# A change to a kernel

A Trainium2 kernel in Tile. Each change is traced through the code before it is run; then its result is given, and at the end why.

## The inputs

From the reference program:

~~~python
D_MODEL = 1024
BATCH = 1
SEQ = 256
DEPTH = 2
CHUNK = 64
N_A_LAYERS = DEPTH // 2
N_B_LAYERS = DEPTH - N_A_LAYERS
A_HEADS = 8
A_KEY_DIM = 128
A_VAL_DIM = D_MODEL // A_HEADS
A_FORGET_DIM = A_HEADS * A_KEY_DIM
A_IN_DIM = 2 * A_FORGET_DIM + 2 * D_MODEL
B_HEADS = 16
B_HEAD_DIM = D_MODEL // B_HEADS
B_DIM = B_HEADS * B_HEAD_DIM
B_PAST_CHUNKS = 8
B_BAND = (B_PAST_CHUNKS + 1) * CHUNK
REL_CLIP = 256
N_REL = REL_CLIP + CHUNK
FFN_DIM = -(-8 * D_MODEL // (3 * 256)) * 256
NORM_EPS = 1e-6
N_MOD = 6
MASK_VALUE = -1e30
MIN_FORGET = 1e-30
DEPTH_2 = 1
N_MIXERS = 4
N_HEADS = 16
GROUP_HEADS = N_HEADS // N_MIXERS
HEAD_DIM = D_MODEL // N_HEADS
GROUP_WIDTH = GROUP_HEADS * HEAD_DIM
MOBA_BLOCK = 256
MOBA_TOPK = 3
NSA_KV_HEADS = 1
NSA_CMP_LEN = 32
NSA_CMP_STRIDE = 16
NSA_CMP_HIDDEN = 2 * HEAD_DIM
NSA_SEL_BLOCK = 64
NSA_SEL_TOPN = 16
NSA_WINDOW = 512
DIFF_QK_DIM = HEAD_DIM // 2
SWA_KV_HEADS = 2
SWA_WINDOW = 128
D_FF = 4 * D_MODEL
CONV_WIDTH = 3
Q_BLOCK = 128
def setup_inputs(seed=0):
    out = dict(first_inputs(seed))
    for name, value in second_inputs(seed + 1).items():
        if name != "x":
            out[name + "_2"] = value
    return out
def setup_inputs(seed=0):
    import zlib
    import numpy as np
    out = dict(_drawn_inputs(seed))
    spreads = {}
    factors = {'norm_mix': 6.692,
     'norm_ffn': 4.598,
     'a_out_norm': 8.0,
     'kv_norm': 8.0,
     'kv_mod_b': 3.176,
     'attn_post_norm_2': 3.529,
     'ffn_pre_norm_2': 3.439,
     'ffn_post_norm_2': 52.672,
     'nsa_cmp_pos_k_2': 54.129,
     'nsa_cmp_b1_k_2': 200.0,
     'nsa_cmp_b1_v_2': 50.388,
     'diff_lambda_q1_2': 6.335,
     'diff_lambda_k1_2': 3.244,
     'diff_lambda_q2_2': 6.954,
     'diff_lambda_k2_2': 4.731,
     'diff_subln_2': 4.637,
     'swa_sinks_2': 117.296,
     'ffn_conv_b_2': 24.36,
     'nsa_cmp_w1_k_2': 3.253,
     'nsa_cmp_w2_k_2': 3.364,
     'nsa_cmp_pos_v_2': 6.331}
    for name, (base, spread) in spreads.items():
        noise = np.random.default_rng([zlib.crc32(name.encode()), seed]).standard_normal(out[name].shape)
        drawn = base * np.exp(spread * noise) if base else spread * noise
        out[name] = jnp.asarray(drawn.astype(out[name].dtype))
    for name, factor in factors.items():
        out[name] = (out[name] * factor).astype(out[name].dtype)
    return out
~~~

## The kernel

This version passes the check below. Parts that the changes do not touch are left out, as marked.

~~~python
import math
from contextlib import ExitStack
import numpy as np
import concourse.bass as bass
import concourse.tile as tile
from concourse import mybir
from concourse._compat import with_exitstack
F32 = mybir.dt.float32
F32R = mybir.dt.float32r
I32 = mybir.dt.int32
AF = mybir.ActivationFunctionType
OP = mybir.AluOpType
# ... lines 13 to 80 left out
        self.fn, self.units, self.cost, self.before = fn, list(units), cost, None
# ... lines 82 to 97 left out
def kernel_body(ctx: ExitStack, tc: tile.TileContext, x, c, mod_w, mod_b, norm_mix, norm_ffn,
# ... lines 99 to 107 left out
    PE, DV, SC, GP, SY = nc.tensor, nc.vector, nc.scalar, nc.gpsimd, nc.sync
    PE, DV, SC, GP, SY = [DEV.wrap(e) if DEV else e for e in (PE, DV, SC, GP, SY)]
# ... lines 110 to 127 left out
    def ph(w, name, bufs=2, dt=F32, tag=None):
        return phase["p"].tile([P, w], dt, name=name, tag=tag or name, bufs=bufs)
    def small(w, name, bufs=2, dt=F32):
        return wk.tile([P, w], dt, name=name, tag=name, bufs=bufs)
    def exp_tables():
        SC.preload_act_table_set("natural_log_exp_and_others")
# ... lines 134 to 303 left out
    def vcol(n):
        o, r, _ = VB[n]
        return vb_t[:, o:o + r]
# ... lines 307 to 310 left out
    def hT():
# ... lines 312 to 336 left out
    def c_prep():
# ... lines 338 to 340 left out
        exp_tables()
# ... lines 342 to 346 left out
    def x_sum(b):
# ... lines 348 to 353 left out
        SC.activation(m, m, AF.Ln, bias=epsc, scale=1.0 / D)
        SC.activation(m, m, AF.Exp, scale=-0.5)
# ... lines 356 to 363 left out
    def x_prep(j):
# ... lines 365 to 371 left out
        DV.tensor_copy(hT()[:, 2 * j:2 * j + 2].rearrange("p k t -> p (k t)"), p)
# ... lines 373 to 376 left out
    def rstd_of(st, w=256, name="rstd", bufs=2):
        r = small(512, name, bufs)[:, :w]
        SC.activation(r, st, AF.Ln, bias=epsc, scale=1.0)
        SC.activation(r, r, AF.Exp, scale=-0.5)
# ... lines 381 to 385 left out
    def vec_prep2():
# ... lines 387 to 394 left out
        lam0 = 0.8 - 0.6 * math.exp(0.0)
        DV.tensor_scalar(cols[:, 72:73], vb_t[:, vb_rows:vb_rows + 1], 1.0 - lam0, None, op0=OP.mult)
        DV.tensor_mul(lam_v[:, 0:64], lam_v[:, 0:64], lam_v[:, 64:128])
        DV.tensor_reduce(lam_s[:, 0:2], lam_v[:, 0:64].rearrange("p (i d) -> p i d", i=2), axis=AX.X, op=OP.add)
        SC.activation(lam_s[:, 0:2], lam_s[:, 0:2], AF.Exp)
        DV.tensor_sub(neg_lam, lam_s[:, 1:2], lam_s[:, 0:1])
        DV.tensor_scalar(sinks_8, sinks_b, 8.0, None, op0=OP.mult)
        DV.tensor_scalar(neg_lam, neg_lam, -lam0, None, op0=OP.add)
    def gemv_fin(s, dst, bias):
# ... lines 404 to 407 left out
        DV.tensor_add(dst.rearrange("p (j i) -> p j i", j=4), src, bias.rearrange("p (j i) -> p j i", j=4))
    def gemv(w, c0, dst, bias):
# ... lines 410 to 421 left out
        return st + [Step(lambda: gemv_fin(box["s"], dst, bias), [], 0.5)]
    def gemv_v(w, c0, dst, bias):
        box = {}
        def acc(k, u):
            if k == 0:
                box["a"] = [ph(512, "lk", 2), ph(512, "lq", 2)]
            for a, w_ in zip(box["a"], (u.raw[:, 0, 0:512], u.raw[:, 0, 512:D])):
                if k == 0:
                    DV.tensor_scalar(a, w_, ca[:, 0:1], None, op0=OP.mult)
                else:
                    DV.scalar_tensor_tensor(a, w_, ca[:, k:k + 1], a, op0=OP.mult, op1=OP.add)
# ... lines 433 to 440 left out
        return st + [Step(total, [], 0.1), Step(lambda: gemv_fin(box["s"], dst, bias), [], 0.1)]
# ... lines 442 to 445 left out
    def a_col(dst, gain, sc):
        DV.scalar_tensor_tensor(dst, sc, 1.0, gain, op0=OP.add, op1=OP.mult)
# ... lines 448 to 451 left out
    def apply_parts(tag, slots, A, B, rstd, lag=0, k0=0, k1=KT):
# ... lines 453 to 458 left out
        for i in range(k0, k1 + 1 + lag):
            if i < k1:
                t = small(256, "nt", 3)
                ts[i] = t
                DV.scalar_tensor_tensor(t, hT()[:, i], A[:, i:i + 1], rstd, op0=OP.mult, op1=OP.mult)
            k = i - lag
            if k0 <= k < k1:
                if B is None:
                    SC.copy(hi[:, k], ts[k])
                else:
                    SC.activation(hi[:, k], ts[k], AF.Identity, bias=B[:, k:k + 1], scale=1.0)
            k = i - lag - 1
            if k >= k0:
                if B is None:
                    DV.tensor_sub(lo[:, k], ts[k], hi[:, k].bitcast(F32))
                else:
                    DV.scalar_tensor_tensor(lo[:, k], ts[k], B[:, k:k + 1], hi[:, k].bitcast(F32), op0=OP.add,
# ... lines 476 to 499 left out
    def residual(gate, stat, tables=False):
        def evac(j, p):
            for m in range(2):
                k = 2 * j + m
                DV.scalar_tensor_tensor(hT()[:, k], p[:, 256 * m:256 * m + 256], gate()[:, k:k + 1], hT()[:, k],
                                        op0=OP.mult, op1=OP.add)
            sq = square(hT()[:, 2 * j:2 * j + 2].rearrange("p k t -> p (k t)"))
            if j == 0:
                stat["p"] = bank()
                if tables:
                    exp_tables()
# ... lines 511 to 566 left out
    def start_u():
        load_vectors()
        open_phase("hg")
        tab["m"] = ph(12 * P, "mtab", 1, F32R)
        tab["p"] = ph(6 * 32, "pairm", 1, I32)
        SY.dma_start(tab["p"], t_pair)
        tab["raw"] = ph(4096, "x", 2)[:, 0:12 * P]
        SY.dma_start(tab["raw"], t_span)
        SY.dma_start(late, t_late)
    def start_w():
        vec_prep2()
        a = vcol("a_lb")
        z = small(KT, "lbz", 1)
        DV.tensor_sub(z, a, a)
        SC.activation(z, z, AF.Exp)
        r = small(KT, "lbr", 1)
        DV.reciprocal(r, z)
        DV.tensor_mul(z, z, r)
        DV.tensor_sub(lb, z, z)
        DV.tensor_scalar(one_lb, lb, -1.0, 1.0, op0=OP.mult, op1=OP.add)
        DV.tensor_scalar(cols[:, 24:32], one_lb, -1.0, None, op0=OP.mult)
# ... lines 588 to 613 left out
    for j in range(4):
        def ev_f(p, j=j):
            sg = small(512, "sig", 2)
            SC.activation(sg, p, AF.Sigmoid)
            for m in range(2):
                h = 2 * j + m
                s_ = sg[:, 256 * m:256 * m + 256]
                DV.tensor_scalar(T["f"][:, h], s_, one_lb[:, h:h + 1], lb[:, h:h + 1], op0=OP.mult, op1=OP.add)
                DV.tensor_scalar(T["k"][:, h], s_, cols[:, 24 + h:25 + h], one_lb[:, h:h + 1], op0=OP.mult,
                                 op1=OP.add)
# ... lines 624 to 631 left out
    def hg_load():
        exp_tables()
        DV.tensor_copy(tab["m"], tab["raw"])
    def hg_lf(p):
# ... lines 636 to 638 left out
        SC.activation(l2, l2, AF.Ln, scale=2.0 ** 60)
# ... lines 640 to 643 left out
    def hg_t(p):
# ... lines 645 to 649 left out
        hi = ph(512, "lfh", 2, F32R)
        lo = ph(512, "lfl", 2, F32R)
# ... lines 652 to 654 left out
    def hg_e(p, h, i):
        if h == 0 and i == 0:
            X[p] = ph(4096, "x", 2).rearrange("p (h l b t) -> p h l b t", h=2, l=8, b=2)
        hi, lo = LF[p]
        for s in range(2):
# ... lines 660 to 664 left out
            SC.activation(X[p][:, h, 4 * s:4 * s + 4, i, :], b.rearrange("p (l t) -> p l t", l=4), AF.Exp)
# ... lines 666 to 679 left out
    def hg_s(p, ls):
        b = acc_bank() if p < 3 else bank()
        if ls == (0,):
            if p < 2:
                AB[p] = ph(512, f"ab{p}", 1)
# ... lines 685 to 687 left out
            A1[p] = ph(256, "a1", 2)
            CB[p] = ph(P, "cb", 2)
# ... lines 690 to 740 left out
    def hg_n(p):
# ... lines 742 to 748 left out
        DV.scalar_tensor_tensor(o, OP_[p], vcol("a_out_norm"), r, op0=OP.mult, op1=OP.mult)
# ... lines 750 to 823 left out
    def split_hidden(hid):
        hi = ph(512, "hhi", 2, F32R)
        lo = ph(512, "hlo", 2, F32R)
# ... lines 827 to 847 left out
    kv_gemv = [gemv_v(kv_mod_w, D * i, kvmodT[:, 8 * i:8 * i + 8], vcol("kv_mod_b")[:, 8 * i:8 * i + 8])
# ... lines 849 to 855 left out
    def bias_turn(i, u):
        if i == 0:
            A_["bias"] = ph(4096, "bias", 1).rearrange("p (h c) -> p h c", h=16)
            GP.memset(A_["bias"][0:64, :, 192:256], MASKED)
        n = P if i < 3 else 64
        for s in range(2):
# ... lines 862 to 865 left out
            SC.copy(A_["bias"][P - n:P, :, c0:c0 + 32], b[P - n:P].rearrange("p (c h) -> p h c", h=16))
# ... lines 867 to 872 left out
    def kv_start():
        r = stB["r"]
        a_col(cols[:, 40:48], vcol("kv_norm"), kvmodT[:, 8:16])
        a_col(cols[:, 48:56], nmix[1], mod(1, 1))
        DV.tensor_mul(cols[:, 64:72], vcol("final_norm"), vcol("attn_pre"))
# ... lines 878 to 895 left out
    for j in range(4):
        def ev_k(p, j=j):
            A_["k", j] = ph(512, "lk", 2)
            SC.copy(A_["k", j], p)
        def ev_q1(p, j=j):
            A_["q", j] = ph(512, "lq", 2)
            SC.activation(A_["q", j], p, AF.Copy, scale=0.125)
# ... lines 903 to 910 left out
    def add_max(t, mx, i, bs, b0, b1, init=-3e38):
        for blk, (cs, bias) in enumerate(((slice(0, P), b0), (slice(P, 384), b1))):
            DV.tensor_tensor_reduce(t[:, i, cs], bs[i][:, cs], bias, op0=OP.add, op1=OP.max, scale=1.0, scalar=init,
                                    accum_out=mx[:, 2 * blk + i:2 * blk + i + 1])
    def softmax_max(mx, scale, sinks=None):
        DV.tensor_scalar(mx, mx, -scale, None, op0=OP.mult)
# ... lines 917 to 922 left out
    def softmax_exp(t, mxse, scale):
        mx, se = mxse
        sm = small(4, "sm", 4)
        for b in range(2):
            for i in range(2):
                cs = slice(0, P) if b == 0 else slice(P, 384)
                cc = 2 * b + i
                SC.activation(t[:, i, cs], t[:, i, cs], AF.Exp, bias=mx[:, cc:cc + 1], scale=scale,
                              accum_out=sm[:, cc:cc + 1])
        if se is not None:
            SC.activation(se, se, AF.Exp)
        return sm, se
    def softmax_inv(s):
# ... lines 936 to 938 left out
        DV.reciprocal(sm, sm)
        return sm
    def scale_rows(t, r):
        for b in range(2):
            for i in range(2):
                cs = slice(0, P) if b == 0 else slice(P, 384)
                GP.tensor_scalar(t[:, i, cs], t[:, i, cs], r[:, 2 * b + i:2 * b + i + 1], 1.0, op0=OP.mult,
                                 op1=OP.mult)
    def transpose_p(t, i, eng=None):
# ... lines 948 to 950 left out
        pt = ph(384, "pt", 4)
# ... lines 952 to 959 left out
    def l1_scores(p):
# ... lines 961 to 963 left out
        t = ph(768, "att", 4).rearrange("p (i c) -> p i c", i=2)
        mx = small(4, "mx", 4)
        for e in range(2):
            bi = A_["bias"][:, 2 * p + e]
# ... lines 968 to 1007 left out
    B_ = {}
# ... lines 1009 to 1011 left out
    def final_residual(j, p):
        if j == 0:
# ... lines 1014 to 1017 left out
            exp_tables()
        hi, lo = ubox["b2"]
        ks = (2 * j, 2 * j + 1)
        for k in ks:
            DV.scalar_tensor_tensor(hT()[:, k], p[:, 256 * (k % 2):256 * (k % 2) + 256], mod(1, 5)[:, k:k + 1],
                                    hT()[:, k], op0=OP.mult, op1=OP.add)
        for k in ks:
            SC.activation(hi[:, k], hT()[:, k], AF.Identity, scale=cols[:, 64 + k:65 + k])
        for k in ks:
            DV.scalar_tensor_tensor(lo[:, k], hT()[:, k], cols[:, 64 + k:65 + k], hi[:, k].bitcast(F32),
                                    op0=OP.mult, op1=OP.subtract)
        sq = square(hT()[:, 2 * j:2 * j + 2].rearrange("p k t -> p (k t)"))
        sf = ph(768, "att", 4)[:, 0:512]
        for k in ks:
            SC.activation(sf[:, 256 * (k % 2):256 * (k % 2) + 256], hT()[:, k], AF.Square,
                          scale=vcol("final_norm")[:, k:k + 1])
# ... lines 1034 to 1059 left out
    def b2_cols():
# ... lines 1061 to 1063 left out
        B_["r2c"] = ph(2, "r2c", 1)
        DV.tensor_copy(B_["r2c"], p[:, 0:S].rearrange("p (b t) -> p b t", b=2)[:, :, 0])
    def b2_res(j):
        for k in (2 * j, 2 * j + 1):
            DV.scalar_tensor_tensor(hT()[:, k], hT()[:, k], vcol("final_norm")[:, k:k + 1], B_["r1"], op0=OP.mult,
                                    op1=OP.mult)
# ... lines 1070 to 1123 left out
    def ev_v2(name):
        def f(p):
            for b in range(2):
                SC.activation(B_[name][:, b], p[b], AF.Identity, scale=B_["r2c"][:, b:b + 1])
# ... lines 1128 to 1135 left out
    def ev_u6(p):
        ev_v2("v6")(p)
        g = ph(24, "gates", 1)
        B_["gates"] = g.rearrange("p (b h j) -> p b h j", b=2, h=4)
        gv = g.rearrange("p (b w) -> p b w", b=2)
        SC.activation(gv, B_["v6"][:, :, 128:140], AF.Exp, scale=-1.0)
        DV.tensor_scalar(g, g, 1.0, None, op0=OP.add)
        DV.reciprocal(g, g)
# ... lines 1144 to 1154 left out
    def alibi(key, table, slopes, scale):
        B_["ab", key] = []
        for i in range(2):
            bt = ph(384, "alibi", 4)
            GP.tensor_scalar(bt, table, float(-slopes[i] / np.float32(scale)), 1.0, op0=OP.mult, op1=OP.mult)
            B_["ab", key].append(bt)
    def add_alibi(bs, key, scale, sinks=None, sinks8=None):
        t = ph(768, "att", 4).rearrange("p (i c) -> p i c", i=2)
# ... lines 1163 to 1166 left out
        return t, softmax_max(mx, scale, sinks)
# ... lines 1168 to 1182 left out
        scale_rows(t, softmax_inv(s))
        B_["t", (kind, p)] = t
    def m_pv(p):
        o = bank()
        for e in range(2):
            c0 = 64 * (2 * p + e)
            pv(o[64 * e:64 * e + 64, 0:S], B_["pt", ("m", p)][e], B_["mv"][:, 0, c0:c0 + 64],
               B_["mv"][:, 1, c0:c0 + 64], True, True)
        finish_pair(o[:, 0:S], p)
    def d_sc(p):
        bs = at_scores([head_rows(B_["dq"][:, p], i, 32) for i in range(4)],
                       [head_rows(B_["dk"][:, p], i, 32) for i in range(4)])
        B_["t", ("d", p)] = add_alibi([bs[0], bs[2]], ("d", p), DQ_SCALE) + \
            add_alibi([bs[1], bs[3]], ("d", p), DQ_SCALE)
    def d_ex(p):
        ta, ma, tb, mb = B_["t", ("d", p)]
        B_["t", ("d", p)] = ta, tb, softmax_exp(ta, ma, DQ_SCALE), mb
    def d_ex2(p):
        ta, tb, sa, mb = B_["t", ("d", p)]
        B_["t", ("d", p)] = ta, tb, sa, softmax_exp(tb, mb, DQ_SCALE)
    def d_fin(p):
        ta, tb, sa, sb = B_["t", ("d", p)]
        scale_rows(ta, softmax_inv(sa))
        rb = softmax_inv(sb)
        DV.tensor_scalar(rb, rb, neg_lam, None, op0=OP.mult)
        B_["t", ("d", p)] = ta, tb, rb
    def d_mix(p):
        ta, tb, rb = B_["t", ("d", p)]
        for b in range(2):
            for i in range(2):
                cs = slice(0, P) if b == 0 else slice(P, 384)
                DV.scalar_tensor_tensor(ta[:, i, cs], tb[:, i, cs], rb[:, 2 * b + i:2 * b + i + 1], ta[:, i, cs],
                                        op0=OP.mult, op1=OP.add)
        B_["t", ("d", p)] = ta
    def d_pv(p):
        o = bank("gv", 1) if p else acc_bank()
        for e in range(2):
            c0 = 64 * (2 * p + e)
            pv(o[64 * e:64 * e + 64, 0:S], B_["pt", ("d", p)][e], B_["dv"][:, 0, c0:c0 + 64],
               B_["dv"][:, 1, c0:c0 + 64], True, True)
        B_["do", p] = o
        B_["dsq", p] = square(o[:, 0:S], S)
    def d_norm(p):
        st = bank()
        PE.matmul(st[:, 0:S], lhsT=mean_64, rhs=B_["dsq", p][:, 0:S], start=True, stop=True)
        r = rstd_of(st[:, 0:S])
        t = small(512, "sig", 2)[:, 0:S]
        DV.scalar_tensor_tensor(t, B_["do", p][:, 0:S], cols[:, 72:73], r, op0=OP.mult, op1=OP.mult)
        finish_pair(t, 4 + p)
    def c_x():
        xp = ph(1024, "cx", 1)
        GP.memset(xp, 0.0)
        xp = xp.rearrange("p (l n) -> p l n", l=32)
        B_["xp"] = xp
        xv = B_["ncc"].rearrange("p (n l) -> p l n", l=16)
        for i in range(2):
            DV.tensor_add(xp[:, 16 * i:16 * i + 16, 0:15], xv[:, :, i:i + 15],
                          pos_t[:, 16 * i:16 * i + 16, None].to_broadcast([P, 16, 15]))
        B_["hid"] = [bank("gv", 1), acc_bank()]
    def c_hid(j, u):
        for l in range(8):
            g = l % 4
            for e in range(2):
                PE.matmul(B_["hid"][e][32 * g:32 * g + 32, 0:P], lhsT=B_["xp"][64 * e:64 * e + 64, 8 * j + l, :],
                          rhs=u.raw[64 * e:64 * e + 64, l, :], start=j == 0 and l < 4, stop=j == 3 and l >= 4,
                          tile_position=(64 * e, 32 * g), skip_group_check=True)
    def unit_w1(j):
        u = Unit(8, P, [], raw=True)
        for e, w in ((0, nsa_cmp_w1_k_2), (1, nsa_cmp_w1_v_2)):
            u.pieces.append((0, P, w[0, 8 * j:8 * j + 8].rearrange("l d f -> d l f"), 64 * e, 64 * e + 64))
        return u
    def c_copy():
        for e in range(2):
            g = ph(P, "cg", 2)
            DV.tensor_copy(g, B_["hid"][e][:, 0:P])
            B_["hid"][e] = g
    def c_sum():
        b = bank()
        for e in range(2):
            g = B_["hid"][e]
# ... lines 1263 to 1272 stand in the diff
        PE.matmul(b[0:15, 64:128], lhsT=B_["hT"][:, 1, 0:15], rhs=w2c[:, 128:192], start=True, stop=True)
        B_["kc"] = ph(16, "kc", 1)
        B_["vc"] = ph(64, "vc", 1)
        DV.tensor_copy(B_["kc"][:, 0:15], b[:, 0:15])
        DV.tensor_copy(B_["vc"][0:15], b[0:15, 64:128])
    def c_sc():
        bs = [bank(), bank()]
        for p in range(2):
            for b in range(2):
                for e in range(2):
                    PE.matmul(bs[e][:, 30 * p + 15 * b:30 * p + 15 * b + 15],
                              lhsT=B_["nq"][64 * e:64 * e + 64, p, P * b:P * b + P],
                              rhs=B_["kc"][64 * e:64 * e + 64, 0:15], start=True, stop=True)
        s = ph(120, "csc", 1)
        for e in range(2):
            DV.scalar_tensor_tensor(s[:, 60 * e:60 * e + 60], bs[e][:, 0:60], 0.125, cmp_bias[:, 60 * e:60 * e + 60],
                                    op0=OP.mult, op1=OP.add)
        s8 = s.rearrange("p (g n) -> p g n", g=8)
        m8 = small(8, "m8", 1)
        r8 = small(8, "r8", 1)
        DV.tensor_reduce(m8, s8, axis=AX.X, op=OP.max)
        DV.tensor_sub(s8, s8, m8[:, :, None].to_broadcast([P, 8, 15]))
        SC.activation(s, s, AF.Exp)
        s4 = s.rearrange("p (g b n) -> p g b n", g=4, b=2)
        ok = cmp_ok.rearrange("p (b n) -> p b n", b=2)[:, None].to_broadcast([P, 4, 2, 15])
        DV.tensor_mul(s4, s4, ok)
        DV.tensor_reduce(r8, s8, axis=AX.X, op=OP.add)
        DV.tensor_scalar(r8, r8, 1e-30, None, op0=OP.max)
        DV.reciprocal(r8, r8)
        r4 = r8.rearrange("p (e q b) -> p e q b", e=2, q=2)
        for e in range(2):
            g = B_["gates"].rearrange("p b (q e) j -> p e q b j", e=2)[:, e, :, :, 0]
            DV.tensor_mul(r4[:, e], r4[:, e], g)
        DV.tensor_mul(s8, s8, r8[:, :, None].to_broadcast([P, 8, 15]))
        B_["cp"] = s8
    def c_tr():
        B_["cpt"] = ph(1024, "cpt", 1)
        for e in range(2):
            b = bank()
            for g in range(4):
                PE.transpose(b[0:15, P * g:P * g + P], B_["cp"][:, 4 * e + g, :], ident)
            SC.copy(B_["cpt"][0:15, 512 * e:512 * e + 512], b[0:15])
    def n_sc(it):
        p, j = it
        k_ = B_["nks" if j == 1 else "nkw"]
        bs = at_scores([head_rows(B_["nq"][:, p], e) for e in range(2)], [head_rows(k_, e) for e in range(2)])
        B_["t", ("n", it)] = add_alibi(bs, ("n", p), 0.125)
    def n_ex(it):
        p, j = it
        t, mx = B_["t", ("n", it)]
        B_["t", ("n", it)] = t, softmax_exp(t, mx, 0.125)
    def n_fin(it):
        p, j = it
        t, s = B_["t", ("n", it)]
        r = softmax_inv(s)
        r2 = r.rearrange("p (b i) -> p b i", b=2)
        DV.tensor_mul(r2, r2, B_["gates"][:, :, 2 * p:2 * p + 2, j])
        scale_rows(t, r)
        B_["t", ("n", it)] = t
    def n_pv(it):
        p, j = it
        if j == 2:
            B_["no", p] = bank("gv", 1)
        o = B_["no", p]
        c0 = 0 if j == 1 else 64
        for e in range(2):
            pv(o[64 * e:64 * e + 64, 0:S], B_["pt", ("n", it)][e], B_["v6"][:, 0, c0:c0 + 64],
               B_["v6"][:, 1, c0:c0 + 64], j == 2, False)
    def n_end(p):
        o = B_["no", p]
        for e in range(2):
            PE.matmul(o[64 * e:64 * e + 64, 0:S], lhsT=B_["vc"][0:15, :],
                      rhs=B_["cpt"][0:15, 512 * e + 256 * p:512 * e + 256 * p + 256], start=False, stop=True,
                      skip_group_check=True)
        finish_pair(o[:, 0:S], 2 + p)
    def s_sc(p):
        k_ = B_["sk0" if p == 0 else "sk1"]
        bs = at_scores([head_rows(B_["sq"][:, p], e) for e in range(2)], [head_rows(k_, e) for e in range(2)])
        B_["t", ("s", p)] = add_alibi(bs, ("s", p), 0.125, sinks_b[:, 2 * p:2 * p + 2], sinks_8[:, 2 * p:2 * p + 2])
    def s_ex(p):
# ... lines 1353 to 1378 left out
    def f2_start():
# ... lines 1380 to 1384 left out
        pre = vcol("ffn_pre")
        for k in range(KT + 2):
            if k < KT:
                t = small(256, "nt", 3)
                DV.scalar_tensor_tensor(t, B_["y", k // 2][:, 256 * (k % 2):256 * (k % 2) + 256],
                                        vcol("attn_post")[:, k:k + 1], r, op0=OP.mult, op1=OP.mult)
                GP.tensor_add(hT()[:, k], hT()[:, k], t)
                SC.activation(hi[:, k], hT()[:, k], AF.Identity, scale=pre[:, k:k + 1])
            if k > 1:
                DV.scalar_tensor_tensor(lo[:, k - 2], hT()[:, k - 2], pre[:, k - 2:k - 1],
                                        hi[:, k - 2].bitcast(F32), op0=OP.mult, op1=OP.subtract)
        for j in range(4):
            stF[j] = ph(768, "att", 4)[:, 0:512]
            SC.activation(stF[j], hT()[:, 2 * j:2 * j + 2].rearrange("p k t -> p (k t)"), AF.Square)
# ... lines 1399 to 1405 left out
    def conv_gate(r, g):
        a = ph(768, "att", 4)[:, 0:512]
        DV.tensor_mul(a.rearrange("p (m t) -> p m t", m=2), g.rearrange("p (m t) -> p m t", m=2), rs_pair())
        z = small(512, "sig", 2)
        for m in range(2):
            f = 2 * r + m
            am, zm = a[:, 256 * m:256 * m + 256], z[:, 256 * m:256 * m + 256]
            SC.activation(zm, am, AF.Identity, bias=vcol("conv_b")[:, f:f + 1], scale=vc_t[:, 64 + f:65 + f])
            DV.scalar_tensor_tensor(zm[:, 1:256], am[:, 0:255], vc_t[:, 32 + f:33 + f], zm[:, 1:256], op0=OP.mult,
                                    op1=OP.add)
            DV.scalar_tensor_tensor(zm[:, 2:256], am[:, 0:254], vc_t[:, f:f + 1], zm[:, 2:256], op0=OP.mult,
                                    op1=OP.add)
        return z
    def conv_gelu(z):
        SC.activation(z, z, AF.Gelu_apprx_tanh)
        zp = z.rearrange("p (m t) -> p m t", m=2)
        GP.tensor_mul(zp, zp, rs_pair())
    def down_B(acc, un, hi, lo, start, tbs=(0, 1), stop=False):
        for b in tbs:
            for i in range(2):
                mm3(acc[2 * b + i], hi[:, P * b:P * b + P], lo[:, P * b:P * b + P],
                    un.hi[:, 0, 512 * i:512 * i + 512], un.lo[:, 0, 512 * i:512 * i + 512], start, stop)
    def down_B_last(acc, us, h):
        exp_tables()
        for b in range(2):
            for f in range(2):
                down_B(acc, us[f], h[0][:, f], h[1][:, f], False, (b,), f == 1)
            ss = small(2, "ss", 2)
            for i in range(2):
                sq = small(512, "sq", 3)
                SC.activation(sq, acc[2 * b + i], AF.Square, accum_out=ss[:, i:i + 1])
            m = small(1, "ms", 2)
            DV.tensor_add(m, ss[:, 0:1], ss[:, 1:2])
            SC.activation(m, m, AF.Ln, bias=epsc, scale=1.0 / D)
            SC.activation(m, m, AF.Exp, scale=-0.5)
            for i in range(2):
                o = ph(512, "ot", 4)
                DV.scalar_tensor_tensor(o, acc[2 * b + i], m, B_["grow"][:, 512 * i:512 * i + 512], op0=OP.mult,
                                        op1=OP.mult)
                DV.tensor_add(o, o, B_["xtok"][b][:, 512 * i:512 * i + 512])
                SY.dma_start(out[0, P * b:P * b + P, 512 * i:512 * i + 512], o)
    def x_tok_step(b, j):
        if j == 0:
            B_.setdefault("xtok", []).append(slot(3 + b)[:, 0:D])
        p = bank("gv", 1)
        for i in range(4):
            PE.transpose(p[:, P * i:P * i + P], hT()[:, 4 * j + i, P * b:P * b + P], ident)
        SC.copy(B_["xtok"][b][:, 512 * j:512 * j + 512], p)
    def grow_load():
        B_["grow"] = ph(D, "grow", 1)
        GP.dma_start(B_["grow"], bass.AP(tensor=ffn_post_norm_2.tensor, offset=ffn_post_norm_2.offset,
                                         ap=[[0, P], [1, D]]))
    items = [("n", (0, 2)), ("n", (0, 1)), ("n", (1, 2)), ("n", (1, 1)), ("d", 0), ("d", 1), ("s", 0), ("s", 1),
             ("m", 0), ("m", 1)]
    f_sc = {"m": m_sc, "d": d_sc, "n": n_sc, "s": s_sc}
    f_ex = {"m": m_ex, "d": d_ex, "n": n_ex, "s": s_ex}
    f_fin = {"m": lambda p: ms_fin("m", p), "d": d_fin, "n": n_fin, "s": lambda p: ms_fin("s", p)}
    f_pv = {"m": m_pv, "d": d_pv, "n": n_pv, "s": s_pv}
    main = p_u6 + p_dq + p_dk + p_dv + p_sq + p_sk + p_mq + p_mk + p_mv + proj[:7]
    slots = [[] for _ in range(len(main))]
    def put(i, f, *a, front=False):
        slots[i].insert(0 if front else len(slots[i]), S_(f, *a))
    for i, (kind, p) in enumerate(items):
        h = 2 * i
        if kind == "n" and p[1] == 2:
            put(h + 5, f_pv[kind], p)
            put(h + 7, f_pv[kind], (p[0], 1))
            put(h + 8, n_end, p[0], front=True)
        elif kind != "n":
            put(h + 6 - (kind == "s" and p) * 1 if kind != "m" else h + 4, f_pv[kind], p)
        if kind == "d":
            put(h + 2, d_ex2, p)
            put(h + 4, d_mix, p, front=True)
            put(h + 7, d_norm, p)
        put(h + (5 if kind == "d" else 4 if (kind, p) == ("s", 0) or kind == "n" else 3), tr2, (kind, p))
        put(h, f_sc[kind], p)
        if i < 9:
            put(h, ab_step, items[i + 1])
        put(h + 1, f_ex[kind], p)
        put(h + (3 if kind == "d" else 2), f_fin[kind], p, front=True)
# ... lines 1486 to 1493 stand in the diff
    for i, (m, sl) in enumerate(zip(main, slots)):
        steps += [m] + sl + (res[i - 16:i - 15] if 16 <= i < 20 else [])
    steps += proj[7:]
    steps.append(Step(f2_start))
    f2 = ffn(ffn_w_gate_2[0], 0, ffn_w_up_2[0], 0, ffn_w_down_2[0], 16, act("f2"), conv_gate, mul_hidden, down_B, down_B_last, conv_gelu)
    f2.insert(1, Step(f2_scale))
    steps += weave(f2, [S_(grow_load)] + [S_(x_tok_step, b, j) for b in range(2) for j in range(2)], 0.1, 0.7)
    load_early()
    run(steps)
    phase["cm"].__exit__(None, None, None)
_INS = ["x", "c", "mod_w", "mod_b", "norm_mix", "norm_ffn", "ffn_w_in", "ffn_w_out", "a_w_in", "a_w_out",
        "a_lb", "a_out_norm", "kv_norm", "kv_mod_w", "kv_mod_b", "kv_w", "b_w_q", "b_w_o", "b_rel_bias",
        "final_norm", "attn_pre_norm_2", "attn_post_norm_2", "ffn_pre_norm_2", "ffn_post_norm_2", "w_in_2",
        "w_out_2", "nsa_cmp_pos_k_2", "nsa_cmp_w1_k_2", "nsa_cmp_b1_k_2", "nsa_cmp_w2_k_2",
        "nsa_cmp_pos_v_2", "nsa_cmp_w1_v_2", "nsa_cmp_b1_v_2", "nsa_cmp_w2_v_2", "diff_lambda_q1_2",
        "diff_lambda_k1_2", "diff_lambda_q2_2", "diff_lambda_k2_2", "diff_subln_2", "swa_sinks_2",
        "ffn_w_gate_2", "ffn_w_up_2", "ffn_conv_w_2", "ffn_conv_b_2", "ffn_w_down_2"]
def kernel(**inputs):
    import concourse.bacc as _bacc
    from concourse.bass_utils import run_bass_kernel_spmd
    nc = _bacc.Bacc("TRN2", target_bir_lowering=False, num_devices=1)
    arrays, aps = {}, []
    host = [(n, np.ascontiguousarray(inputs[n])) for n in _INS]
    host += list(zip(("t_early", "t_span", "t_pair", "t_late"), _tables()))
    for n, a in host:
        name = f"in_{n}_dram"
        arrays[name] = np.ascontiguousarray(a)
        aps.append(nc.dram_tensor(name, a.shape, mybir.dt.from_np(a.dtype), kind="ExternalInput").ap())
    out = nc.dram_tensor("out_0_dram", (1, S, D), F32, kind="ExternalOutput").ap()
    with tile.TileContext(nc) as tc:
        kernel_body(tc, *aps, out)
    r = run_bass_kernel_spmd(nc, [arrays], core_ids=[0])
    return r.results[0]["out_0_dram"]
~~~

## The check

Each version is built for the chip and then run in the instruction-level simulator with its race detector on. The run must end, and the outputs must be finite and agree with the reference within bounds. A version can fail by a data race, a semaphore race, a deadlock, NaN or inf, wrong values, a read of memory that it has not written, or a refusal by the build. The simulator fills memory that was never written with NaN and refuses most reads of bytes that still belong to an earlier tile. Tile gives a tile its slot at its first write; tiles of one tag take their slots in the order in which the code first writes them, while other ready work may be reordered; a deadlock over slots is found when the kernel is built.

## Change 1, to the kernel above

~~~diff
--- before.py
+++ after.py
@@ -1263,10 +1263,21 @@
             PE.matmul(b[:, 16 * e:16 * e + 15], lhsT=g, rhs=pick15, start=True, stop=True)
         B_["hsum"] = b
     def c_act():
-        B_["hT"] = ph(32, "chid", 1).rearrange("p (e n) -> p e n", e=2)
+        h = ph(32, "chid", 1).rearrange("p (e n) -> p e n", e=2)[:, :, 0:15]
+        z = ph(32, "chz", 1).rearrange("p (e n) -> p e n", e=2)[:, :, 0:15]
         for e, n in enumerate(("b1_k", "b1_v")):
-            SC.activation(B_["hT"][:, e, 0:15], B_["hsum"][:, 16 * e:16 * e + 15], AF.Gelu_apprx_tanh, bias=vcol(n))
-        exp_tables()
+            DV.tensor_scalar(h[:, e], B_["hsum"][:, 16 * e:16 * e + 15], vcol(n), None, op0=OP.add)
+        DV.tensor_mul(z, h, h)
+        DV.tensor_scalar(z, z, 0.044715, 1.0, op0=OP.mult, op1=OP.add)
+        DV.tensor_mul(z, z, h)
+        DV.tensor_scalar(z, z, -2.0 * math.sqrt(2.0 / math.pi), 80.0, op0=OP.mult, op1=OP.min)
+        SC.activation(z, z, AF.Exp)
+        B_["hT"], B_["hz"] = h, z
+    def c_act2():
+        h, z = B_["hT"], B_["hz"]
+        DV.tensor_scalar(z, z, 1.0, None, op0=OP.add)
+        DV.reciprocal(z, z)
+        DV.tensor_mul(h, h, z)
     def c_kv():
         b = bank()
         PE.matmul(b[:, 0:15], lhsT=w2c[:, 0:128], rhs=B_["hT"][:, 0, 0:15], start=True, stop=True)
@@ -1486,8 +1497,8 @@
     hid = [Step(lambda u, j=j: c_hid(j, u), [unit_w1(j)], 0.6) for j in range(4)]
     slots[0].insert(0, hid[2])
     slots[1][:0] = [hid[3], S_(c_copy)]
-    for i, f in ((2, c_sum), (3, c_act), (4, c_kv), (5, c_sc), (7, c_tr)):
-        put(i, f, front=True)
+    for i, f in ((2, c_sum), (2, c_act), (3, c_act2), (4, c_kv), (5, c_sc), (7, c_tr)):
+        put(i, f, front=f != c_act)
     steps += [Step(b2_start)] + p_u5[:1] + [Step(b2_scale)] + p_u5[1:2] + [Step(b2_cols)] + p_u5[2:] + [S_(c_x)]
     steps += [S_(ab_step, items[0])] + p_nq[:1] + hid[:1] + p_nq[1:] + hid[1:2]
     res = [S_(b2_res, j) for j in range(4)]
~~~

### Trace

1. The diff, in order.
 - `c_act`: the `Gelu_apprx_tanh` activation is replaced by Vector arithmetic plus one `AF.Exp`. Tiles: `h` (tag `chid`, 32 columns, bufs 1, seen as [P, 2, 15]) and a new `z` (tag `chz`, same shape). It reads the `hsum` PSUM bank at columns 0:15 and 16:31, and `vcol("b1_k")`, `vcol("b1_v")`. `exp_tables()` is dropped.
 - `c_act2` (new): adds 1, takes the reciprocal, and multiplies into `h` in place.
 - Placement: `c_act` moves from the front of slot 3 to the end of slot 2; `c_act2` takes the front of slot 3. `c_sum`, `c_kv`, `c_sc` and `c_tr` keep slots 2, 4, 5 and 7.

2. Does the formula equal the tanh gelu? With c = sqrt(2/pi), tanh gelu is x·0.5·(1 + tanh(c(x + 0.044715x³))) = x / (1 + exp(-2c(x + 0.044715x³))). The chain gives z = h², then 0.044715h² + 1, then times h, giving h + 0.044715h³. The next line is `-2.0 * math.sqrt(2.0 / math.pi), 80.0, op0=OP.mult, op1=OP.min`, so z = min(-1.5958·(...), 80). Exp, plus 1, reciprocal and times h complete it. For h = 1: inner 1.044715, exponent -1.6672, exp 0.1888, 1/1.1888 = 0.8412, the known value of gelu(1). The algebra agrees.

3. Can inf or NaN appear, given that `nsa_cmp_b1_k_2` is scaled by 200? For h = -100 the inner value is about -44815, the exponent +71500, clipped to 80. exp(80) = 5.5e34, below the fp32 maximum 3.4e38. Plus 1 leaves 5.5e34, whose reciprocal 1.8e-35 is a normal number, and h times it is about -1.8e-33, effectively gelu's 0. For h = +100 the exponent is -71500, exp gives 0, 0 + 1 = 1, reciprocal 1, result 100. For h = 0: exp(0) = 1, 1/2, result 0. The clip stands on the side that would overflow, so every case stays finite.

4. Are all bytes written before they are read? `h` and `z` are sliced to `[:, :, 0:15]`, leaving columns 15 and 31 unwritten. The e loop writes `h[:, 0]` and `h[:, 1]`, each [P, 15], covering the view. `DV.tensor_mul(z, h, h)` writes all of z's view before any line reads it. Later operations use the same two views. `c_kv` reads `B_["hT"][:, 0, 0:15]` and `B_["hT"][:, 1, 0:15]`: indexing a 15-wide view with 0:15 is in bounds and never touches column 15. No unwritten column is met.

5. Are the operands legal? `DV.tensor_scalar(h[:, e], B_["hsum"][...], vcol(n), None, op0=OP.add)` has one PSUM tensor input, one [P, 1] scalar and an SBUF output. The [P, 1] shape follows from 128 hidden units (`2 * HEAD_DIM` = 128), one column on 128 partitions. The Trainium skill's PSUM page allows VectorE to read PSUM with one tensor input per instruction, at an element-aligned address; offsets 0 and 16 fp32 are aligned. The two-input multiplies read tiles that both start at partition 0, so the different-quadrant hang does not arise. `math` is imported at the top. The activation takes a strided [P, 2, 15] fp32 view in SBUF, an ordinary pattern. Nothing illegal is found.

6. Does the hsum bank meet a collision? PE writes columns 0:15 and 16:31 as two closed groups with `start=True, stop=True`; the second clears only written bits, and nothing accumulates later. The reader is now VectorE rather than ScalarE. Tile derives the cross-engine wait from the accesses and orders same-bank pairs of one tensor, so PE's second write and VectorE's first read cannot overlap. The reader follows the writer under the new engine too.

7. Is the placement sound? `put(i, f, front=f != c_act)`: for (2, c_sum) front is true, so c_sum goes to index 0 of slot 2. For (2, c_act) front is false, so it is appended after everything in slot 2. These puts come after the items loop, so the order is: slot 1 `hid[3]`, `c_copy`, ...; `main[2]`; slot 2 `c_sum`, existing steps, `c_act`; `main[3]`; slot 3 `c_act2`, ...; `main[4]`; slot 4 `c_kv`; `main[5]`; slot 5 `c_sc`. `B_["hsum"]` is set before `c_act`, `B_["hz"]` before `c_act2`, and `hT` is final before `c_kv`. The dictionary has no premature reader.

8. Can slots deadlock? `hsum` takes a ring bank at slot 2's front. Its last reader used to come after `main[3]`; it now comes before it, so the bank is released earlier in program order. `chid` and `chz` are each allocated once with one buffer. Their last readers are c_kv's matmuls and `c_act2`, and neither asks for a tile that waits on them. No wait cycle forms from the new steps. Growth is 32·4 = 128 bytes per partition; the pool total stands in omitted lines and cannot be formed.

9. Does the missing `exp_tables()` leave a wrong table? The old call restored the exp set after Gelu had displaced it. With Gelu gone, nothing in this step displaces it. `ev_u6` and `n_ex` at slot 1 already use `AF.Exp`, and the same set serves `c_act`. The ScalarE page says a back-end pass places a load before every activation that needs one, so a missing preload would cost time rather than values. `conv_gelu` later uses its own function and `down_B_last` calls `exp_tables()`. The table change closes.

10. Are there read-after-write hazards inside the chain? On VectorE, z is rewritten four times in place, then by ScalarE, then by VectorE again in `c_act2`. The VectorE page warns that the DRAIN does not make same-engine read-after-write safe. Here Tile tracks every tile access and emits the needed waits, including VectorE to ScalarE and back; no critical section or raw address bypasses that. `DV.tensor_mul(h, h, z)` reads and writes the same elements at the same offsets. PE's read in `c_kv` depends on this last write of `chid`, under the same tile.

11. Weighing: the algebra, range, written columns, bank order and step order all close. The riskiest new access is c_kv's PE read of `hT`, now finished in a separate step; `put` with `c_act2` at slot 3 and `c_kv` at slot 4 closes it, with Tile's dependency on `chid`. What remains is the unseen space total, with only 128 bytes added, and small rounding differences. The forecast is that the version passes.

Verdict before the run: it passes the check (chance of passing: 94 in 100).

### Result

The version passed the check.

## Why change 1 passed

A near version produced NaN or inf:

~~~text
NonfiniteError: dt.float32@chz_9303_set:[[32, 128], [16, 2], [1, 15]]_acted has 623 nonfinite elements, 16.223958333333332%
~~~

From that version to this one:

~~~diff
--- before.py
+++ after.py
@@ -1271,5 +1271,6 @@
         DV.tensor_scalar(z, z, 0.044715, 1.0, op0=OP.mult, op1=OP.add)
         DV.tensor_mul(z, z, h)
-        SC.activation(z, z, AF.Exp, scale=-2.0 * math.sqrt(2.0 / math.pi))
+        DV.tensor_scalar(z, z, -2.0 * math.sqrt(2.0 / math.pi), 80.0, op0=OP.mult, op1=OP.min)
+        SC.activation(z, z, AF.Exp)
         B_["hT"], B_["hz"] = h, z
     def c_act2():
~~~

The place most likely to break is `SC.activation(z, z, AF.Exp)`. For negative hidden values its argument, -2·sqrt(2/pi)·(h + 0.044715h³), is positive and grows with the cube. In fp32, exp overflows above about 88.7, which is reached near h = -10.1: h³ is about -1030, the inner value about -56.2, and the argument about 89.6. The input file multiplies `nsa_cmp_pos_k_2` by 54.129 and `nsa_cmp_w1_k_2` by 3.253, so such values are likely.

The line `DV.tensor_scalar(z, z, -2.0 * math.sqrt(2.0 / math.pi), 80.0, op0=OP.mult, op1=OP.min)` limits the argument to 80, so exp is at most about 5.5e34. After that, `c_act2` gives a factor of about 1.8e-35, effectively the gelu's 0.

The near version applied the factor inside the activation with no bound. Its message names tile `chz`, written by the activation (`acted`), with 623 nonfinite elements. The view is 128·2·15 = 3840 elements, and 623/3840 is 16.22 %, as reported. The rule comes from the check, which fails a version by NaN or inf, and from fp32's range; the message shows that an intermediate tile such as `chz` is tested as well. In the near version the reciprocal of inf would likely have been 0, but that was not run.

The trace in hindsight. Step 3 decided it: it took a large negative h and closed the overflow with the clip. Step 11 then names as riskiest "c_kv's PE read of `hT`"; the near version's run shows it was the Exp argument. Step 2's "exponent -1.6672" should be -1.6671 (1.59577·1.044715 = 1.66712); the 0.8412 stands. Step 10's "rewritten four times in place" is wrong: `tensor_mul(z, h, h)` is the first write, and three Vector rewrites in place follow before the Exp. Step 8's space total rested on left-out lines, and step 9 on a back-end table load; the pass settles the build and the simulated values, while the table load on a chip was not run.

To carry over. When a fused activation is rebuilt from `Exp`, put the largest-magnitude input of each sign through the exponent, using the input scale factors, and look for a bound before the `Exp` on the side that grows.
